# A change to a kernel

A Trainium2 kernel in raw Bass. Each change is traced through the code before it is run; then its result is given, and at the end why.

## The inputs

From the reference program:

~~~python
D_MODEL = 1024
BATCH = 1
SEQ = 1024
DEPTH = 1
DEC_BATCH = 8
DEC_SEQ = 8
PAST_LEN = 2048
PAGE_SIZE = 128
H_ATT = 8
DH_ATT = 64
H_IDX = 8
D_IDX = 64
TOPK_MAX = 256
Q_BLOCK = 128
LRU_W = 512
LRU_BLOCKS = 8
LRU_BS = LRU_W // LRU_BLOCKS
CONV_W = 4
LRU_C = 8.0
H_MEM = 4
DH_MEM = 128
N_MEM = 256
D_FF = 2816
N_BRANCH = 3
EPS = 1e-6
IN_SIZES = (H_ATT * DH_ATT, H_ATT * DH_ATT, H_ATT * DH_ATT, H_IDX * D_IDX, D_IDX, H_IDX,
            LRU_W, LRU_W, H_MEM * DH_MEM, N_BRANCH * D_MODEL)
D_IN = sum(IN_SIZES)
kernel_name = "hybrid_dsa_rglru_memxattn_macaron_step"
~~~

The reference program's inputs, by name, type and shape:

~~~text
x_prompt: float32 [1, 1024, 1024]
x_sample: float32 [8, 8, 1024]
cache_k: float32 [1, 160, 128, 8, 64]
cache_v: float32 [1, 160, 128, 8, 64]
cache_kidx: float32 [1, 160, 128, 64]
page_table: int32 [8, 16]
cache_mem_k: float32 [1, 8, 256, 4, 128]
cache_mem_v: float32 [1, 8, 256, 4, 128]
state_conv: float32 [1, 8, 3, 512]
state_h: float32 [1, 8, 512]
mem_prompt: float32 [1, 256, 1024]
norm_ffn1_g: float32 [1, 1024]
w_ffn1_in: float32 [1, 1024, 5632]
w_ffn1_out: float32 [1, 2816, 1024]
norm_mix_g: float32 [1, 1024]
w_in: float32 [1, 1024, 6728]
q_norm_g: float32 [1, 64]
k_norm_g: float32 [1, 64]
w_attn_o: float32 [1, 512, 1024]
conv_w: float32 [1, 4, 512]
conv_b: float32 [1, 512]
lru_wa: float32 [1, 8, 64, 64]
lru_ba: float32 [1, 512]
lru_wi: float32 [1, 8, 64, 64]
lru_bi: float32 [1, 512]
lru_lambda: float32 [1, 512]
w_lru_o: float32 [1, 512, 1024]
norm_mem_g: float32 [1, 1024]
w_mem_kv: float32 [1, 1024, 1024]
mem_q_norm_g: float32 [1, 128]
mem_k_norm_g: float32 [1, 128]
w_mem_o: float32 [1, 512, 1024]
w_out: float32 [1, 1024, 1024]
norm_ffn2_g: float32 [1, 1024]
w_ffn2_in: float32 [1, 1024, 5632]
w_ffn2_out: float32 [1, 2816, 1024]
~~~

## The kernel

This version passes the check below. Parts that the changes do not touch are left out, as marked.

~~~python
from contextlib import ExitStack, contextmanager
import numpy as np
import concourse.bass as bass
from concourse import mybir
F32 = mybir.dt.float32
F32R = mybir.dt.float32r
BF16 = mybir.dt.bfloat16
I32 = mybir.dt.int32
ALU = mybir.AluOpType
ACT = mybir.ActivationFunctionType
AX = mybir.AxisListType
P = 128
SEQ = 1024
DEC_B = 8
DEC_T = 8
NS = DEC_B * DEC_T
# ... lines 17 to 20 left out
H = 8
DH = 64
HD = H * DH
PAGE = 128
PAGES = 16
PAST = PAGE * PAGES
N_KEYS = PAST + DEC_T
TOPK = 256
H_MEM = 4
N_MEM = 256
# ... lines 31 to 51 left out
    def at(self, name, shape, dt, offset):
        self.n += 1
        return self.nc.alloc_sbuf_tensor_at(f"{name}_{self.n}", shape, dt, offset=offset)
# ... lines 55 to 57 left out
    def sem(name):
        given.append(nc.alloc_semaphore(name=name))
        return given[-1]
# ... lines 61 to 63 left out
AT_H = 16512
AT_W = AT_H + 2 * KT * NT * 4
AT_C = AT_W + 9 * 4096
AT_X = AT_C + 4096
AT_A = AT_X + KT * NT * 4
AT_END = 229344
AT_B = AT_END - 14592
def transposes_pe(pe, nc, jobs, ident, bank, ready, evicted, done):
    for n, job in enumerate(jobs):
        for sem, value in job["needs"]:
# ... lines 74 to 76 left out
        at = 0
        for src in job["src"]:
            rows, cols = src.shape
            mm = pe.transpose(bank[n % len(bank)][0:cols, at:at + rows], src, ident[0:rows, 0:rows])
            at += job.get("step", rows)
        mm.then_inc(done, 1)
def transposes_evict(eng, copy, jobs, which, bank, done, evicted):
    for n, job in enumerate(jobs):
        if n % 2 != which:
            continue
        eng.wait_ge(done, n + 1)
# ... lines 88 to 90 left out
        self.bank, self.x, self.chunks, self.gain, self.ones, self.hi, self.lo = bank, x, chunks, gain, ones, hi, lo
# ... lines 92 to 140 left out
        self.bank, self.x, self.gain, self.ones, self.hi, self.lo = bank, x, gain, ones, hi, lo
# ... lines 142 to 144 left out
        self.after = scratch + 2 * NT * 4
# ... lines 146 to 236 left out
def products(pe, out, w_hi, w_lo, a_hi, a_lo, ks, start, stop, flip=False):
    n = len(ks)
    for i, (kw, ka) in enumerate(ks):
        for j, (w, a) in enumerate(((w_hi, a_hi), (w_hi, a_lo), (w_lo, a_hi))):
            left, right = (a(ka), w(kw)) if flip else (w(kw), a(ka))
            mm = pe.matmul(out, left, right, start=(start and i == 0 and j == 0),
# ... lines 243 to 247 left out
        self.bank, self.norm, self.x, self.h_hi, self.h_lo = bank, norm, x, h_hi, h_lo
# ... lines 249 to 291 left out
    def unit(self, pe, i, u, before=None, after=None):
# ... lines 293 to 387 left out
        bank, sg, up, pr, rs = self.bank, self.sg, self.up, self.pr, self.norm.rs
# ... lines 389 to 440 left out
def decoder_step(nc, I, O):
    ctx = ExitStack()
    with ctx:
        mem = Memory(nc)
        bank_t = ctx.enter_context(nc.psum_tensor("bank", [P, 8, 512], F32))
        bank = [bank_t[:, b, :] for b in range(8)]
        h_hi = mem.at("h_hi", [P, KT, NT], F32R, AT_H)
        h_lo = mem.at("h_lo", [P, KT, NT], F32R, AT_H + KT * NT * 4)
        raw = mem.at("raw", [P, 3, 1024], F32, AT_W)
        w_hi = mem.at("w_hi", [P, 3, 1024], F32R, AT_W + 3 * 4096)
        w_lo = mem.at("w_lo", [P, 3, 1024], F32R, AT_W + 6 * 4096)
        x = mem.at("x", [P, KT, NT], F32, AT_X)
        ident = mem.at("ident", [P, P], F32, AT_C)
        ones = mem.at("ones", [P, P], F32, AT_C + 512)
        ones_half = mem.at("ones_half", [P, P], F32, AT_C + 1024)
        ident16 = mem.at("ident16", [P, P], BF16, AT_C + 1536)
        par = mem.at("par", [P, N_ROWS], F32, AT_C + 1792)
        def column(name, k=0, n=1):
            return par[:, ROWS[name] + k:ROWS[name] + k + n]
        misc = dict(cb=mem.at("cb", [P, P], F32, AT_C + 2208), cb16=mem.at("cb16", [P, P], BF16, AT_C + 2720),
                    t8=mem.at("t8", [P, DEC_T], F32, AT_C + 2976), cb8=mem.at("cb8", [NS, DEC_T], F32, AT_C + 3008),
                    b8=mem.at("b8", [NS, NS], F32, AT_C + 3040),
# ... lines 463 to 469 stand in the diff
        scratch = {name: dram(f"kept_{name}", (n, P, NT)) for name, n in
                   (("q", 4), ("k", 4), ("qm", 4), ("lx", 4), ("lg", 4), ("y", 4), ("g", 24))}
        with phase(nc) as sem:
            norm1 = RootedWhole(sem, mem, bank[6:8], x, column("g_ffn1", 0, KT), ones, h_hi, h_lo, "_ffn1",
                                AT_A + 36864, AT_END - 1024)
            feed1 = Feed(sem, mem, bank, norm1, x, h_hi, h_lo, raw, w_hi, w_lo, I["w_ffn1_in"][0], I["w_ffn1_out"][0],
                         "_ffn1")
            set_sp, set_pool, set_boxes, set_before, set_act, set_dve, set_constants = setup_and_feed(
                nc, sem, mem, bank, feed1, x, ident, ones, ones_half, ident16, par, misc, I)
            norm_mix = NormBehind(sem, mem, [bank[0], bank[1], bank[3]], feed1, x, column("g_mix", 0, KT), ones, h_hi,
                                  h_lo, "_mix", AT_END - 21504)
            mix_sp, mix_pool, mix_pe, mix_act, mix_dve, mix_after_down, mix_next = mixing_inputs(
                nc, sem, mem, bank, feed1, norm_mix, x, x_kept, h_hi, h_lo, raw, w_hi, w_lo, ident, I, O, scratch,
                bias, bias_s, rep, misc, column)
# ... lines 484 to 511 left out
        qT = mem.at("qT", [P, 4, NT], F32, AT_H)
# ... lines 513 to 516 left out
        rq = mem.at("rq", [P, 8, 12], F32, AT_B - 512)
        with phase(nc) as sem:
            keys_and_heads(nc, sem, mem, bank, ident, ones, column, raw, w_hi, w_lo, qT, kT, qmT, mkT, mv, rq, I, O,
                           scratch, mix_next)
        with phase(nc) as sem:
            attention(nc, sem, mem, bank, bank_t, ident, ident16, qT, kT, qmT, mkT, mv, rq, bias, bias_s, rep, I, O)
        with phase(nc) as sem:
# ... lines 524 to 527 left out
            mg_sp, mg_pool, mg_pe, mg_act, mg_dve, mg_before, mg_ring_free = merge(
                nc, sem, mem, bank, feed2, x, raw, w_hi, w_lo, qT, qmT, x_kept, I, scratch)
            res_sp, res_after_down, res_pe, res_act, res_dve = results(nc, sem, mem, bank, feed2, x, ident, O)
# ... lines 531 to 556 left out
def setup_and_feed(nc, sem, mem, bank, feed, x, ident, ones, ones_half, ident16, par, misc, I):
# ... lines 558 to 567 left out
    turned = sem("turned")
    evicted = [sem("evicted_act"), sem("evicted_dve")]
# ... lines 570 to 578 left out
    jobs = [dict(src=[prow[:, :]], dst=par[:, :], psum=lambda b: b[:, 0:N_ROWS],
                 needs=[(made, 3), (rows_loaded, 16 * (len(params) + 4))])]
    for t, (t0, w) in enumerate(TT):
        for half in range(2):
            jobs.append(dict(
                src=[xin[0:w, t, (4 * half + q) * P:(4 * half + q + 1) * P] for q in range(4)],
# ... lines 585 to 591 left out
    def turn(pe, n):
# ... lines 593 to 597 left out
        at = 0
        for src in job["src"]:
            rows, cols = src.shape
            mm = pe.transpose(slot(n)[0:cols, at:at + rows], src, ident[0:rows, 0:rows])
            at += rows
        mm.then_inc(turned, 1)
    def evict(eng, copy, n):
        job = jobs[n]
        eng.wait_ge(turned, n + 1)
        copy(job["dst"], job["psum"](slot(n))).then_inc(evicted[n % 2], 1)
    last_job = (6, 12, 18)
    def on_sp(sp):
        for r, n, src in params:
            sp.dma_start(prow[r:r + n, :], src).then_inc(rows_loaded, 16)
# ... lines 612 to 615 left out
    def on_pool(pool):
        pool.memset(ident[:, :], 0.0).then_inc(cleared, 1)
# ... lines 618 to 620 left out
        for m in (ident, ident16):
            pool.affine_select(out=m[:, :], in_=m[:, :], compare_op=ALU.not_equal, fill=1.0, base=0,
                               pattern=[[-1, P]], channel_multiplier=1).then_inc(made, 1)
    def boxes(pool):
# ... lines 625 to 632 left out
        pool.affine_select(out=b8v, in_=b8v, compare_op=ALU.is_ge, fill=0.0, base=0,
                           pattern=[[-8, DEC_B], [0, DEC_T]], channel_multiplier=1).then_inc(boxed, 1)
        pool.wait_ge(boxed, 1)
        pool.affine_select(out=b8v, in_=b8v, compare_op=ALU.is_ge, fill=0.0, base=7,
                           pattern=[[8, DEC_B], [0, DEC_T]], channel_multiplier=-1).then_inc(boxed, 1)
# ... lines 638 to 676 left out
    def constants(dve):
# ... lines 678 to 683 left out
        for e in range(2):
            dve.tensor_copy(misc["spread"][DH:DH + H, e * NS:(e + 1) * NS].rearrange("p (h t) -> p h t", h=H),
                            ident[DH:DH + H, DH:DH + H].unsqueeze(2).to_broadcast([H, H, DEC_T]))
        for e in range(2):
            rows = slice(e * NS, (e + 1) * NS)
            dve.tensor_reduce(t8[rows, :], ident[rows, rows].rearrange("p (b t) -> p t b", b=DEC_B), AX.X, ALU.add)
# ... lines 690 to 694 left out
def results(nc, sem, mem, bank, feed, x, ident, O):
    rows = mem.at("rows", [P, 9, D], F32, AT_H)
    turned, evicted = sem("y_turned"), sem("y_evicted")
# ... lines 698 to 702 left out
    def turn(pe, m):
# ... lines 704 to 707 left out
        for q in range(4):
            mm = pe.transpose(bank[m % 3][0:w, q * P:(q + 1) * P], x[:, 4 * half + q, t0:t0 + w], ident[:, :])
        mm.then_inc(turned, 1)
    def by_dve(m, eng):
        if m >= 10 and m % 2:
            eng.wait_ge(evicted_dve, (m - 10) // 2 + 1)
        else:
            eng.wait_ge(evicted, m + 1 if m < 10 else 10 + (m - 10) // 2 + 1)
# ... lines 716 to 727 left out
    def evict(eng, copy, m, sem_):
        t, half = divmod(m, 2)
        w = TT[t][1]
        eng.wait_ge(turned, m + 1)
# ... lines 732 to 748 left out
        self.bank, self.feed, self.x, self.gain, self.ones, self.hi, self.lo = bank, feed, x, gain, ones, hi, lo
# ... lines 750 to 826 left out
class Indexer:
    def __init__(self):
# ... lines 829 to 833 left out
        for i in self.order[:-1]:
            keys = (i + 1) * P
            mine = [(i, h, k0, min(512, keys - k0)) for h in range(H) for k0 in range(0, keys, 512)]
# ... lines 837 to 849 left out
def mixing_inputs(nc, sem, mem, bank, feed, norm, x, x_kept, h_hi, h_lo, raw, w_hi, w_lo, ident, I, O, scratch, bias, bias_s, rep, misc, column):
# ... lines 851 to 862 left out
    turn_of = {n: m for m, n in enumerate(staged)}
    at = AT_X
    def place(name, shape, dt, size):
        nonlocal at
        t = mem.at(name, shape, dt, at)
        at += (size + 31) // 32 * 32
        assert at <= AT_B
        return t
    stage = place("stage", [P, 2, 9 * P], F32, 2 * 9 * P * 4)
    S_s = place("S_s", [NS, PAST + DEC_T], F32, (PAST + DEC_T) * 4)
# ... lines 873 to 877 left out
    table = place("table", [1, DEC_B * PAGES], I32, DEC_B * PAGES * 4)
    qi_s = place("qi_s", [P, DEC_B, 2, H, DEC_T], F32, 2 * DEC_B * NS * 4)
# ... lines 880 to 885 left out
    qq = place("qq", [P, H, P], F32R, H * P * 4)
    kw_rows = place("kw_rows", [P, 9, DH + H], F32, 9 * (DH + H) * 4)
# ... lines 888 to 890 left out
    at_late = AT_X + 9216 + (PAST + DEC_T) * 4
# ... lines 892 to 898 left out
    xs = later("xs", [P, DEC_B, 3 + DEC_T], 88 * 4)
# ... lines 900 to 920 left out
    evicted = sem("mix_evicted")
# ... lines 922 to 936 left out
    def dst_of(n):
        kind, j, _ = units[n]
        s = turn_of[n] % 2
# ... lines 940 to 948 left out
    for n in staged:
        s = turn_of[n] % 2
# ... lines 951 to 974 left out
    def on_sp(sp):
        def store(n):
            for dst, src in dst_of(n):
                sp.dma_start(dst, src).then_inc(stored[turn_of[n] % 2], 16)
        for n in range(N + 3):
# ... lines 980 to 1016 left out
            if n - 3 in turn_of:
# ... lines 1018 to 1036 left out
    def on_pool(pool):
        def kidx_pages(job):
# ... lines 1039 to 1041 left out
            for g in range(4):
                at = b * PAGES + 4 * c + g
# ... lines 1044 to 1094 left out
    def on_pe(pe):
        def sample_turn(job):
# ... lines 1097 to 1101 left out
            for g in range(2):
                mm = pe.transpose(bank[7][:, g * P:(g + 1) * P],
                                  kx[:, job % 8, 2 * g:2 * g + 2, :].rearrange("p g d -> p (g d)"), ident[:, :])
            mm.then_inc(kx_turned, 1)
        def sample_dots(job):
            b = job % DEC_B
            pe.wait_ge(kx_copied, job + 1)
            if job == 0:
                pe.wait_ge(qi_placed, 2 * H)
# ... lines 1111 to 1129 left out
        def new_sum():
            pe.wait_ge(srelu, ix.sample_jobs + 1)
            pe.wait_ge(s_evicted, 4)
            for b in range(DEC_B):
                mm = pe.matmul(bank[5][0:NS, 0:DEC_T], wsel[0:NS, b, 0, :], relu_s[0:NS, 0, 8 * b:8 * b + 8],
# ... lines 1135 to 1147 left out
        def turn_v(n):
# ... lines 1149 to 1155 left out
            for g, (a, b) in enumerate(V_TILES):
                for t in range(a, b):
                    t0, w = TT[t]
                    mm = pe.transpose(bank[3 + g][0:w, (t - a) * P:(t - a + 1) * P], vt[:, j % 2, t0:t0 + w],
                                      ident[:, :])
                mm.then_inc(v_turned, 1)
        def turn_states():
            pe.wait_ge(state_in, 16)
            for j in range(LT):
                mm = pe.transpose(bank[7][:, j * 24:(j + 1) * 24], state[:, j * P:(j + 1) * P], ident[0:24, 0:24])
            mm.then_inc(state_turned, 1)
        def turn_tails():
            pe.wait_ge(scanned, LT)
            for j in range(LT):
                mm = pe.transpose(bank[6][0:36, j * P:(j + 1) * P], tail[:, j, :], ident[:, :])
# ... lines 1171 to 1183 left out
        for q, (n, c) in enumerate(order):
# ... lines 1185 to 1202 left out
            if n == EARLY and c == 0:
                pe.wait_ge(evicted, KW_DONE)
                for t, (a, rows) in enumerate(TT):
                    if t % 2 == 0 and t >= 4:
                        pe.wait_ge(kw_copied, t - 2)
                    pe.transpose(bank[3 + t % 4][0:rows, 0:P], kw[:, a:a + rows],
                                 ident[:, :]).then_inc(kw_turned, 1)
                pe.matmul(bank[7][:, 0:NS], misc["spread"][DH:DH + H, :],
                          kw[DH:DH + H, SEQ:NT], start=True, stop=True).then_inc(kw_turned, 1)
# ... lines 1212 to 1233 left out
    def on_act(act):
# ... lines 1235 to 1241 left out
        def v_rows(n):
            j, m = units[n][1], turn_of[n]
# ... lines 1244 to 1253 left out
        def evict(q):
# ... lines 1255 to 1258 left out
            src = bank[q % 3][:, 0:w]
            if kind == "kw":
                act.copy(kw[:, t0:t0 + w], src).then_inc(evicted, 1)
            elif kind == "qi":
                act.copy(qi[:, j, t0:t0 + w], src).then_inc(evicted, 1)
            elif kind == "lx":
                if j >= 1 and c == 0:
                    act.wait_ge(x_used, j)
                if c < 2:
                    act.copy(xp[:, 3 + t0:3 + t0 + w], src).then_inc(evicted, 1)
                else:
                    act.copy(xp[:, 3 + t0:LXT], bank[q % 3][:, 0:SEQ - t0]).then_inc(lx_there, 1)
                    act.copy(xs[:, :, 3:3 + DEC_T], bank[q % 3][:, SEQ - t0:w].rearrange("p (b t) -> p b t", b=DEC_B)
                             ).then_inc(evicted, 1)
            elif kind == "lg":
                if j >= 2 and c == 0:
                    act.wait_ge(y_done, j - 1)
                act.activation(gl[:, j % 2, t0:t0 + w], src, ACT.Gelu_apprx_tanh).then_inc(evicted, 1)
                act.wait_ge(evicted, q + 1)
                act.sem_inc(lg_there, 1)
            elif kind == "v":
                if j == 0 and c == 0:
                    act.wait_ge(summed, len(ix.jobs))
                act.copy(vt[:, j % 2, t0:t0 + w], src).then_inc(evicted, 1)
            else:
                m = turn_of[n]
# ... lines 1285 to 1287 left out
                if kind == "g":
                    act.activation(dst, src, ACT.Sigmoid).then_inc(evicted, 1)
                else:
                    act.copy(dst, src).then_inc(evicted, 1)
# ... lines 1292 to 1330 left out
        for q, (n, c) in enumerate(order):
# ... lines 1332 to 1339 left out
            if n == EARLY and c == 0:
                for t, (a, rows) in enumerate(TT):
                    act.wait_ge(kw_turned, t + 1)
                    act.copy(kw_rows[0:rows, t, :], bank[3 + t % 4][0:rows, 0:DH + H]).then_inc(kw_copied, 1)
# ... lines 1344 to 1356 left out
            if 0 <= s - 2 <= ix.sample_jobs and (s - 2) % DEC_B == DEC_B - 1 or s - 2 == ix.sample_jobs:
# ... lines 1358 to 1364 left out
                else:
                    act.copy(S_s[:, PAST:PAST + DEC_T], bank[5][0:NS, 0:DEC_T]).then_inc(s_evicted, 1)
# ... lines 1367 to 1394 left out
    def on_dve(dve):
        steps = [0]
        def after(ins):
            ins.then_inc(sel, 1)
# ... lines 1399 to 1402 left out
        scale = H ** -0.5 * DH ** -0.5
# ... lines 1404 to 1406 left out
        dve.tensor_scalar(kw_rows[:, 0:8, DH:DH + H], kw_rows[:, 0:8, DH:DH + H], scale, None,
# ... lines 1408 to 1433 left out
        for h in range(H):
            for half in range(2):
                rows = slice(half * DH, (half + 1) * DH)
                at_h = h % 2 * DH
                src = qi[at_h:at_h + DH, h // 2, SEQ:NT]
                dve.tensor_copy(qi_s[half * DH:(half + 1) * DH, :, half, h, :],
                                src.rearrange("p (b t) -> p b t", b=DEC_B)).then_inc(qi_placed, 1)
        n = [0]
        def then(ins):
            n[0] += 1
            ins.then_inc(step, 1)
# ... lines 1445 to 1468 left out
        def convolve(j):
# ... lines 1470 to 1477 left out
            for k in range(4):
                w = column("conv_w", 4 * k + j)
                src = ((conv[:, 0:SEQ], xp[:, k:k + SEQ]), (cs, xs[:, :, k:k + DEC_T]))
                for part, (dst, x_) in enumerate(src):
                    if k == 0:
                        ins = dve.tensor_scalar(dst, x_, w, column("conv_b", j), ALU.mult, ALU.add)
                    else:
                        ins = dve.scalar_tensor_tensor(dst, x_, w, dst, ALU.mult, ALU.add)
                    if k == 3 and part == 1:
                        ins.then_inc(conv_done, 1)
                    elif part == 0:
                        n[0] += 1
                        ins.then_inc(step, 1)
                    else:
                        then(ins)
            dve.tensor_copy(tail[:, j, 0:3], xp[:, SEQ:LXT])
            dve.tensor_copy(tail[:, j, 3:27].rearrange("p (b s) -> p b s", b=DEC_B),
                            xs[:, :, DEC_T:DEC_T + 3]).then_inc(x_used, 1)
# ... lines 1496 to 1499 left out
        def scan(j):
# ... lines 1501 to 1511 left out
            dve.tensor_copy(tail[:, j, 28:36], hh[:, SEQ:NT].rearrange("p (b t) -> p b t", b=DEC_B)[
                :, :, DEC_T - 1]).then_inc(scanned, 1)
# ... lines 1514 to 1519 left out
        def add_head(i, m):
# ... lines 1521 to 1524 left out
            if h == 0:
                ins = dve.tensor_scalar(dst, relu[:, m % 4, 0:w], weight, None, ALU.mult)
            else:
                dve.wait_ge(summed, m - (ix.of_block[i][-1] + 1 - ix.of_block[i][0]) // H + 1)
                ins = dve.scalar_tensor_tensor(dst, relu[:, m % 4, 0:w], weight, dst, ALU.mult, ALU.add)
            ins.then_inc(summed, 1)
# ... lines 1531 to 1536 left out
        def sample_bar():
            dve.wait_ge(s_evicted, 5)
            new = S_s[:, PAST:PAST + DEC_T]
# ... lines 1540 to 1546 left out
        for at_p, p in enumerate(ix.order):
            scores = S_s[:, :] if p == "S" else S[:, (p + 1) % 2, 0:(p + 1) * P]
            rows = NS if p == "S" else P
            following = add_jobs(ix.order[at_p + 1]) if at_p + 1 < len(ix.order) else []
            rounds = TOPK // 8
            for r_ in range(rounds):
                if steps[0]:
                    dve.wait_ge(sel, steps[0])
                after(dve.max(top8[0:rows, :], scores))
                dve.wait_ge(sel, steps[0])
                after(dve.match_replace(scores, top8[0:rows, :], scores, TAKEN))
                for f, args in between.get((p, r_), []):
                    f(*args)
                for f, args in following[len(following) * r_ // rounds:len(following) * (r_ + 1) // rounds]:
                    f(*args)
# ... lines 1562 to 1569 stand in the diff
        if n in (12, 21):
            norm.pe_sum(pe, (n - 12) // 9)
    return on_sp, on_pool, on_pe, on_act, on_dve, after_down, (N + 2) % 3
def keys_and_heads(nc, sem, mem, bank, ident, ones, column, raw, w_hi, w_lo, qT, kT, qmT, mkT, mv, rq, I, O, scratch, first_slot):
    tiles = [("k", j) for j in range(4)] + [("q", j) for j in range(4)] + [("qm", j) for j in range(4)]
    N, M = len(tiles), 8
    KR, QR = 8, 12
    at = AT_X + 8192
    def place(name, shape, dt, size):
        nonlocal at
        t = mem.at(name, shape, dt, at)
        at += (size + 31) // 32 * 32
        assert at <= AT_B - 512
        return t
    sq = place("hsq", [P, 2, NT], F32, 2 * NT * 4)
# ... lines 1585 to 1603 left out
    home = {"k": kT, "q": qT, "qm": qmT}
# ... lines 1605 to 1627 left out
    with nc.Block() as block:
# ... lines 1629 to 1688 left out
        def _(pe):
            def w(which, u):
                return lambda k: which[:, slot(u), k * P:(k + 1) * P]
            def keys(u):
# ... lines 1693 to 1727 left out
            def turn_keys(j):
                pe.wait_ge(k_normed, 3 * (j + 1))
                for g, (a, b) in enumerate(V_TILES):
                    if 3 * j + g >= 2:
                        pe.wait_ge(k_evicted, 3 * j + g - 1)
                    for t in range(a, b):
                        t0, w_ = TT[t]
                        mm = pe.transpose(bank[6 + (3 * j + g) % 2][0:w_, (t - a) * P:(t - a + 1) * P],
                                          kT[:, j, t0:t0 + w_], ident[:, :])
                    mm.then_inc(k_turned, 1)
            pe.wait_ge(m_scaled, 2)
            for g in range(4):
                for k in range(2):
                    for t in range(2):
                        at_ = (2 * g + k) * P
                        mm = pe.transpose(bank[3 + g][:, (2 * k + t) * P:(2 * k + t + 1) * P],
                                          m_n[:, t, at_:at_ + P], ident[:, :])
                mm.then_inc(m_turned, 1)
            pe.wait_ge(m_low, KT)
            keys(0)
# ... lines 1748 to 1750 left out
            for u in range(1, 4):
                keys(u)
# ... lines 1753 to 1776 left out
            for t, (t0, w_) in enumerate(TT[0:8]):
                mm = pe.transpose(bank[3][0:w_, t * QR:(t + 1) * QR], qs[:, t0:t0 + w_], ident[0:QR, 0:QR])
# ... lines 1779 to 1784 left out
            for t in range(2):
                for h in range(4):
                    mm = pe.transpose(bank[t][:, h * P:(h + 1) * P], mkT[:, h, t * P:(t + 1) * P], ident[:, :])
# ... lines 1788 to 1790 left out
        def _(act):
# ... lines 1792 to 1806 left out
            def copy_values(p):
                a, b = (0, 1) if slot(4 + 2 * p) < slot(5 + 2 * p) else (1, 0)
                for t in range(2):
                    act.wait_ge(ready, 4 + 2 * p + t + 1)
                    v = mv[:, t, 2 * p * P:(2 * p + 2) * P].rearrange("p (a c) -> p a c", a=2)
                    src = bank[6 + t][:, 0:2 * P].rearrange("p (a c) -> p a c", a=2)
                    if a == 0:
                        act.copy(v, src).then_inc(copied, 1)
                    else:
                        act.copy(v[:, 1, :], src[:, 0, :])
                        act.copy(v[:, 0, :], src[:, 1, :]).then_inc(copied, 1)
# ... lines 1818 to 1888 left out
        def _(dve):
# ... lines 1890 to 1910 left out
            dve.tensor_copy(spread_k[:, :, :].rearrange("r n (e p) -> r (n e) p", e=2),
                            ident[0:KR, 0:KR].unsqueeze(2).to_broadcast([KR, KR, DH])).then_inc(spreads, 1)
# ... lines 1913 to 1917 left out
            dve.tensor_copy(spread_q[:, 0:4, :].rearrange("r n (e p) -> r (n e) p", e=2),
                            ident[0:QR, 0:8].unsqueeze(2).to_broadcast([QR, 8, DH]))
            dve.tensor_copy(spread_q[:, 4:8, :],
                            ident[0:QR, 8:12].unsqueeze(2).to_broadcast([QR, 4, P])).then_inc(spreads, 1)
# ... lines 1922 to 1945 left out
                t = home[kind][:, j, SEQ:NT]
                dve.scalar_tensor_tensor(t, t, gains[:, 0:1] if kind == "q" else gains[:, 1:2],
                                         bank[4][:, n * NS:(n + 1) * NS], ALU.mult, ALU.mult).then_inc(q_normed, 1)
def par_columns(cols, j):
    return cols.rearrange("p (b k) -> p b k", k=LT)[:, :, j]
def attention_plan():
    jobs = []
    for i in (0, 7, 1, 6, 2, 5, 3, 4):
        jobs += [("att", i, h) for h in range(H)] + [("mem", i, h) for h in range(H_MEM)]
    slots = [
        [("kt", 0), ("kt", 1), ("kt", 2), ("kt", 3)],
        [("sc", 0), ("kt", 4), ("kt", 5), ("kt", 6), ("kt", 7)],
        [("sc", 1), ("kt", 8), ("kt", 9), ("kt", 10), ("kt", 11)],
        [("sc", 2), ("kt", 12), ("kt", 13), ("kt", 14), ("kt", 15)],
# ... lines 1960 to 1966 stand in the diff
        [],
    ]
    plan = []
    turns = 0
    def add(*entry):
        nonlocal turns
        turn = None
        if entry[0] in ("turn", "oturn", "kt", "pt", "mpt", "ot", "mot"):
            turn = turns
            turns += 1
        plan.append((entry, turn))
    n = len(jobs)
    for s in range(n + 2):
        if s < n:
            add("scores", s)
        if 0 <= s - 2:
            add("values", s - 2)
            kind, i, h = jobs[s - 2]
            if (kind, h) in (("att", H - 1), ("mem", H_MEM - 1)):
# ... lines 1986 to 1996 left out
def attention(nc, sem, mem, bank, bank_t, ident, ident16, qT, kT, qmT, mkT, mv, rq, bias, bias_s, rep, I, O):
    jobs, plan = attention_plan()
    at = AT_X + 8192
    def place(name, shape, dt, size):
        nonlocal at
        t = mem.at(name, shape, dt, at)
        at += (size + 31) // 32 * 32
        assert at <= AT_B - 512, (name, at - AT_B)
        return t
    KR, UP = 6, PAGES + 2
    kt4 = mem.at("kt4", [P, 2, 4, 512], F32, AT_H + 12 * NT * 4)
    v_ring = mem.at("v_ring", [P, UP, 512], F32, AT_W)
    vp = place("vp", [P, 8, 512], F32, 16384)
    k_ring = place("k_ring", [P, KR, 512], F32, KR * 2048)
# ... lines 2011 to 2019 stand in the diff
    om_ = place("om", [32, 512], F32, 2048)
    vn = place("vn", [DEC_T, 512], F32, 2048)
    mks = place("mks", [P, 4, N_MEM], F32, 4096)
    pm = place("pm", [32, N_MEM], F32, 1024)
    ptm = place("ptm", [P, 2, 32], F32, 256)
    stats = place("stats", [P, 16], F32, 64)
    nm, rsum, rinv, top = stats[:, 0:4], stats[:, 4:8], stats[:, 8:12], stats[:, 12:16]
    st = mem.at("st", [P, 8], F32, AT_C + 3552)
    table = mem.at("table2", [1, DEC_B * PAGES], I32, AT_C + 3584)
    turn_bank = [bank[4], bank[7]]
    table_in, vp_in = sem("table_in"), sem("vp_in")
    k_in = [sem(f"k_in{i}") for i in range(KR)]
    v_in = [sem(f"v_in{i}") for i in range(3)]
    vn_in = sem("vn_in")
    built0, built = sem("qbd_zero"), sem("qbd_built")
    scored, topped, maxed = sem("scored"), sem("topped"), sem("maxed")
    exped, inverted = sem("exped"), sem("inverted")
    valued, normed = sem("valued"), sem("normed")
# ... lines 2038 to 2044 stand in the diff
    use_of = {}
    for entry, _ in plan:
        if entry[0] in ("sc", "msc", "pv", "mpv"):
            use_of[entry] = len(use_of)
    def root(s):
        what, i, h = jobs[s]
        at_h = h if what == "att" else H + h
        return rq[:, i, at_h:at_h + 1]
    def wait_turn(eng, turn):
        eng.wait_ge(evicted[turn % 2], turn // 2 + 1)
    def last_turn(s):
        blocks = jobs[s][1] + 1 if jobs[s][0] == "att" else 2
        g = (blocks - 1) // 4 * 4
        return turn_of[("turn", s, g, blocks - g)]
    def turns_of(s):
        blocks = jobs[s][1] + 1 if jobs[s][0] == "att" else 2
        return [turn_of[("turn", s, g, min(4, blocks - g))] for g in range(0, blocks, 4)]
    def evict(eng, copy, me, entry, turn):
        if turn is None or turn % 2 != me:
            return
        b = turn_bank[me]
        eng.wait_ge(turned, turn + 1)
        kind = entry[0]
        if kind == "turn":
            _, s, g, w = entry
            if s >= 1:
                eng.wait_ge(valued, s)
            copy(pt[:, g:g + w, :], b[:, 0:w * P].rearrange("p (g n) -> p g n", n=P)).then_inc(evicted[me], 1)
        elif kind == "oturn":
            s = entry[1]
            dst = qT if jobs[s][0] == "att" else qmT
            i = jobs[s][1]
            copy(dst[:, :, i * P:(i + 1) * P], b.rearrange("p (g n) -> p g n", g=4)).then_inc(evicted[me], 1)
        elif kind == "kt":
            _, b_, u = entry
            if u < PAGES:
                g = u // 4
                if 4 * b_ + g >= 2:
                    older = (b_, g - 2) if g >= 2 else (b_ - 1, g + 2)
                    eng.wait_ge(used5, use_of[("sc", *older)] + 1)
                dst = kt4[:, g % 2, :, (u % 4) * P:(u % 4 + 1) * P]
            else:
                if b_ >= 1:
                    eng.wait_ge(used5, use_of[("msc", b_ - 1)] + 1)
                dst = mks[:, :, (u - PAGES) * P:(u - PAGES + 1) * P]
            copy(dst, b.rearrange("p (g n) -> p g n", g=4)).then_inc(evicted[me], 1)
        elif kind == "pt":
# ... lines 2092 to 2101 stand in the diff
            copy(ptm[:, :, :], b[:, 0:64].rearrange("p (g n) -> p g n", g=2)).then_inc(evicted[me], 1)
        elif kind == "ot":
# ... lines 2104 to 2112 stand in the diff
            src = b[:, 0:160].rearrange("p (j c) -> p j c", c=40)[:, :, 0:DEC_T]
            copy(qmT[:, :, SEQ + 8 * b_:SEQ + 8 * b_ + 8], src).then_inc(evicted[me], 1)
    with nc.Block() as block:
        @block.sync
        def _(sp):
            sp.dma_start(table[:, :], I["page_table"].rearrange("b g -> (b g)").rearrange(
                "(a n) -> a n", a=1)).then_inc(table_in, 16)
            sp.dma_start(vp[:, :, :], O["new_v_prompt"][0, 0].rearrange("(t p) h d -> p t (h d)", p=P)
                         ).then_inc(vp_in, 16)
            sp.wait_ge(table_in, 16)
            for b in range(DEC_B):
                pages = {}
                def page(u):
                    if u not in pages:
                        at = b * PAGES + u
                        pages[u] = sp.value_load(table[0:1, at:at + 1], min_val=0, max_val=I["cache_k"].shape[1] - 1)
                    return pages[u]
                def source(name, mem_name, u):
                    if u < PAGES:
                        return I[name][0][bass.ds(page(u), 1)].rearrange("a p h d -> p (a h d)")
                    return I[mem_name][0][b].rearrange("(t p) h d -> t p (h d)", p=P)[u - PAGES]
                for u in range(UP):
                    n = b * UP + u
                    if n >= KR:
                        before = divmod(n - KR, UP)
                        sp.wait_ge(turned, turn_of[("kt", *before)] + 1)
                    sp.dma_start(k_ring[:, n % KR, :], source("cache_k", "cache_mem_k", u)).then_inc(k_in[n % KR], 16)
                    if u == 0 and b >= 1:
                        sp.wait_ge(used5, use_of[("pv", b - 1)] + 1)
                        sp.wait_ge(used5, use_of[("mpv", b - 1)] + 1)
                    sp.dma_start(v_ring[:, u, :], source("cache_v", "cache_mem_v", u)).then_inc(v_in[u // 8], 16)
                    if u == 0:
                        sp.dma_start(vn[:, :], O["new_v_sample"][0][b].rearrange("t h d -> t (h d)")
# ... lines 2146 to 2152 stand in the diff
                for e in range(2):
                    h = 2 * j + e
# ... lines 2155 to 2161 stand in the diff
                pool.tensor_copy(qmbd[:, :, h, h * 8:h * 8 + 8],
                                 qmT[:, h, SEQ:NT].rearrange("p (b t) -> p b t", b=DEC_B)).then_inc(built, 1)
        @block.tensor
        def _(pe):
            for entry, turn in plan:
                kind, s = entry[0], entry[1]
                if turn is not None and turn >= 2:
                    wait_turn(pe, turn - 2)
                tb = turn_bank[turn % 2] if turn is not None else None
                if kind == "scores":
                    what, i, h = jobs[s]
                    b0 = 2 * (s % 2)
                    if s >= 2:
                        pe.wait_ge(exped, s - 1)
# ... lines 2176 to 2178 left out
                    else:
                        r = slice((h % 2) * DH, (h % 2) * DH + DH)
                        keys = (i + 1) * P
                        for c, k0 in enumerate(range(0, keys, 512)):
                            w = min(512, keys - k0)
# ... lines 2184 to 2186 left out
                            mm = pe.matmul(out, qT[r, h // 2, i * P:(i + 1) * P], kT[r, h // 2, k0:k0 + w],
                                           start=False, stop=True)
                    mm.then_inc(scored, 1)
                elif kind == "turn":
                    _, s, g, w = entry
                    pe.wait_ge(exped, s + 1)
                    for q in range(w):
                        mm = pe.transpose(tb[:, q * P:(q + 1) * P], pb[:, s % 2, (g + q) * P:(g + q + 1) * P],
                                          ident[:, :])
                    mm.then_inc(turned, 1)
                elif kind == "values":
# ... lines 2198 to 2204 left out
                    if what == "att":
                        for j in range(i + 1):
                            mm = pe.matmul(bank[6][:, h * DH:(h + 1) * DH], pt[:, j, :],
                                           vp[:, j, h * DH:(h + 1) * DH], start=(j == 0), stop=(j == i))
                    else:
                        for j in range(2):
                            mm = pe.matmul(bank[6][:, h * P:(h + 1) * P], pt[:, j, :], mv[:, j, h * P:(h + 1) * P],
                                           start=(j == 0), stop=(j == 1))
                    mm.then_inc(valued, 1)
                elif kind == "oturn":
                    pe.wait_ge(normed, s + 1)
                    for j in range(4):
                        mm = pe.transpose(tb[:, j * P:(j + 1) * P], o_sb[:, j * P:(j + 1) * P], ident[:, :])
                    mm.then_inc(turned, 1)
                elif kind == "kt":
                    n = s * UP + entry[2]
                    pe.wait_ge(k_in[n % KR], 16 * (n // KR + 1))
                    for j in range(4):
                        mm = pe.transpose(tb[:, j * P:(j + 1) * P], k_ring[:, n % KR, j * P:(j + 1) * P], ident[:, :])
                    mm.then_inc(turned, 1)
                elif kind == "sc":
                    _, b, g = entry
                    if use_of[entry]:
                        pe.wait_ge(freed5, use_of[entry])
                    if b == 0 and g == 0:
                        pe.wait_ge(built, 12)
                    w = 512 if g < 4 else DEC_T
                    if g < 4:
# ... lines 2233 to 2245 stand in the diff
                    pe.wait_ge(freed5, use_of[entry])
                    for u in (PAGES, PAGES + 1):
                        wait_turn(pe, turn_of[("kt", s, u)])
                    for h in range(H_MEM):
                        mm = pe.matmul(bank[5][0:32, 0:N_MEM], qmbd[:, s, h, :], mks[:, h, :], start=(h == 0),
# ... lines 2251 to 2279 stand in the diff
                elif kind == "ot":
                    pe.wait_ge(s_norm, s + 1)
                    pe.transpose(tb[:, 0:P], os_[:, :], ident[:, :]).then_inc(turned, 1)
                elif kind == "mpt":
                    pe.wait_ge(m_exp, s + 1)
                    for j in range(2):
                        mm = pe.transpose(tb[:, j * 32:(j + 1) * 32], pm[:, j * P:(j + 1) * P], ident[0:32, 0:32])
                    mm.then_inc(turned, 1)
                elif kind == "mpv":
                    pe.wait_ge(freed5, use_of[entry])
                    wait_turn(pe, turn_of[("mpt", s)])
                    pe.wait_ge(v_in[2], 32 * (s + 1))
                    for j in range(2):
                        mm = pe.matmul(bank[5][0:32, :], ptm[:, j, :], v_ring[:, PAGES + j, :], start=(j == 0),
                                       stop=(j == 1))
                    mm.then_inc(used5, 1)
                elif kind == "mot":
                    pe.wait_ge(m_norm, s + 1)
                    for j in range(4):
                        mm = pe.transpose(tb[:, j * 32:(j + 1) * 32], om_[:, j * P:(j + 1) * P], ident[0:32, 0:32])
                    mm.then_inc(turned, 1)
        @block.scalar
        def _(act):
            for entry, turn in plan:
                kind, s = entry[0], entry[1]
                evict(act, act.copy, 0, entry, turn)
                if kind == "exp":
                    what, i, h = jobs[s]
                    b0 = 2 * (s % 2)
                    keys = (i + 1) * P if what == "att" else N_MEM
                    act.wait_ge(maxed, s + 1)
                    if s >= 2:
                        act.wait_ge(turned, last_turn(s - 2) + 1)
                    if s >= 4:
                        act.wait_ge(inverted, s - 3)
                    act.activation(pb[:, s % 2, 0:keys], bank_t[:, b0:b0 + 2, :].rearrange("p b n -> p (b n)")[:, 0:keys],
                                   ACT.Exp, bias=nm[:, s % 4:s % 4 + 1], scale=root(s),
                                   accum_out=rsum[:, s % 4:s % 4 + 1]).then_inc(exped, 1)
                elif kind == "sc":
                    _, b, g = entry
# ... lines 2320 to 2326 stand in the diff
                    act.activation(ps[:, :], ps[:, :], ACT.Exp, bias=st[:, 0:1], accum_out=st[:, 1:2]).then_inc(s_exp, 1)
                elif kind == "msc":
                    act.wait_ge(m_max, s + 1)
                    if s >= 1:
                        act.wait_ge(turned, turn_of[("mpt", s - 1)] + 1)
                    act.activation(pm[:, :], bank[5][0:32, 0:N_MEM], ACT.Exp, bias=st[0:32, 3:4],
                                   accum_out=st[0:32, 4:5]).then_inc(m_exp, 1)
                    act.wait_ge(m_exp, s + 1)
# ... lines 2335 to 2343 stand in the diff
                if kind == "scores":
                    what, i, h = jobs[s]
                    b0 = 2 * (s % 2)
                    keys = (i + 1) * P if what == "att" else N_MEM
                    dve.wait_ge(scored, s + 1)
                    if s >= 4:
                        dve.wait_ge(exped, s - 3)
                    dve.tensor_reduce(top[:, s % 4:s % 4 + 1], bank_t[:, b0:b0 + 2, :].rearrange(
                        "p b n -> p (b n)")[:, 0:keys], AX.X, ALU.max, negate=True).then_inc(topped, 1)
                    dve.wait_ge(topped, s + 1)
                    dve.tensor_tensor(nm[:, s % 4:s % 4 + 1], top[:, s % 4:s % 4 + 1], root(s),
                                      ALU.mult).then_inc(maxed, 1)
                elif kind == "values":
                    what, i, h = jobs[s]
# ... lines 2358 to 2362 left out
                    if h == 0 and s >= 1:
                        dve.wait_ge(turned, turn_of[("oturn", s - 1)] + 1)
                    dve.tensor_scalar(o_sb[:, h * w:(h + 1) * w], bank[6][:, h * w:(h + 1) * w],
                                      rinv[:, s % 4:s % 4 + 1], None, ALU.mult).then_inc(normed, 1)
                elif kind == "soft":
# ... lines 2368 to 2370 left out
                    dve.tensor_reduce(st[:, 0:1], ps[:, :], AX.X, ALU.max, negate=True).then_inc(s_max, 1)
                elif kind == "scale":
# ... lines 2373 to 2375 left out
                    dve.tensor_scalar(ps[:, :], ps[:, :], st[:, 2:3], None, ALU.mult).then_inc(s_scaled, 1)
# ... lines 2377 to 2380 left out
                elif kind == "pv":
                    dve.wait_ge(used5, use_of[entry] + 1)
                    if s >= 1:
                        dve.wait_ge(turned, turn_of[("ot", s - 1)] + 1)
# ... lines 2385 to 2387 left out
                elif kind == "mpv":
# ... lines 2389 to 2392 left out
                    if s >= 1:
                        dve.wait_ge(turned, turn_of[("mot", s - 1)] + 1)
# ... lines 2395 to 2397 left out
def merge(nc, sem, mem, bank, feed, x, raw, w_hi, w_lo, qT, qmT, x_kept, I, scratch):
# ... lines 2399 to 2408 left out
    branches = [("w_attn_o", qT), ("w_mem_o", qmT), ("w_lru_o", oy)]
# ... lines 2410 to 2602 left out
OUTS = [("y_prompt", (1, SEQ, D)), ("y_sample", (DEC_B, DEC_T, D)), ("new_k_prompt", (1, 1, SEQ, H, DH)),
        ("new_v_prompt", (1, 1, SEQ, H, DH)), ("new_kidx_prompt", (1, 1, SEQ, DH)),
        ("new_mem_k_prompt", (1, 1, N_MEM, H_MEM, P)), ("new_mem_v_prompt", (1, 1, N_MEM, H_MEM, P)),
        ("new_conv_prompt", (1, 1, 3, LRU_W)), ("new_h_prompt", (1, 1, LRU_W)),
        ("new_k_sample", (1, DEC_B, DEC_T, H, DH)), ("new_v_sample", (1, DEC_B, DEC_T, H, DH)),
        ("new_kidx_sample", (1, DEC_B, DEC_T, DH)), ("new_conv_sample", (1, DEC_B, 3, LRU_W)),
# ... lines 2609 to 2620 left out
~~~

## The check

Each version is built for the chip and then run in the instruction-level simulator with its race detector on. The run must end, and the outputs must be finite and agree with the reference within bounds. A version can fail by a data race, a semaphore race, a deadlock, NaN or inf, wrong values, a read of memory that it has not written, or a refusal by the build. The simulator fills memory that was never written with NaN and refuses most reads of bytes that still belong to an earlier tile.

## Change 1, to the kernel above

~~~diff
--- before.py
+++ after.py
@@ -463,7 +463,7 @@
                     spread=mem.at("spread", [P, 2 * NS], F32, AT_C + 3296))
         bias = mem.at("bias", [P, 36 * P], BF16, AT_B)
         bias_s = mem.at("bias_s", [NS, PAST + DEC_T], BF16, AT_B + 9216)
-        rep = mem.at("rep", [NS, DEC_B, NS], BF16, AT_B + 9216 + 4128)
+        rep = mem.at("rep", [NS, DEC_B * NS + 16], BF16, AT_B + 9216 + 4128)
         def dram(name, shape):
             return nc.dram_tensor(name, shape, F32, kind="Internal").ap()
         x_kept = dram("x_kept", (P, KT, NT))
@@ -1562,8 +1562,9 @@
             dve.wait_ge(sel, steps[0])
             dst = bias_s[:, :] if p == "S" else bias[:, bias_at(p):bias_at(p + 1)]
             after(dve.tensor_scalar(dst, scores, BARRED * 1.25, BIG, ALU.is_gt, ALU.mult))
+        dve.memset(rep[:, DEC_B * NS:DEC_B * NS + 16], 0.0)
         for b in range(DEC_B):
-            dve.tensor_scalar(rep[:, b, :].rearrange("p (h t) -> p h t", h=H),
+            dve.tensor_scalar(rep[:, b * NS:(b + 1) * NS].rearrange("p (h t) -> p h t", h=H),
                               t8[0:NS, :].unsqueeze(1).to_broadcast([NS, H, DEC_T]), b8[:, 8 * b:8 * b + 1], None,
                               ALU.mult)
     def after_down(pe, n):
@@ -1960,7 +1961,7 @@
         [("sc", 3), ("sc", 4)],
         [("soft",), ("kt", 16), ("kt", 17)],
         [("scale",), ("msc",)],
-        [("pt", 0), ("pt", 1), ("pt", 2)],
+        [("pt", 0), ("pt", 1), ("pt", 2), ("pt", 3), ("pt", 4)],
         [("pv",), ("mpt",)],
         [("mpv",), ("ot",)],
         [("mot",)],
@@ -2011,9 +2012,9 @@
     pb = place("pb", [P, 2, SEQ], F32, 8192)
     pt = place("pt", [P, 8, P], F32, 4096)
     ps = place("ps", [P, PAST + DEC_T], F32, (PAST + DEC_T) * 4)
-    own = place("own", [P, NS], F32, NS * 4)
-    pts = place("pts", [P, PAGES + 1, NS], F32, (PAGES + 1) * NS * 4)
-    qbd = place("qbd", [P, DEC_B, 4, NS], F32, 8192)
+    pts = place("pts", [P, (PAGES + 1) * NS + 16], F32, ((PAGES + 1) * NS + 16) * 4)
+    qbd = place("qbd", [P, DEC_B * 4 * NS + 16], F32, 8192 + 64)
+    qbd4 = qbd[:, 0:DEC_B * 4 * NS].rearrange("p (b j n) -> p b j n", b=DEC_B, j=4)
     qmbd = place("qmbd", [P, DEC_B, 4, 32], F32, 4096)
     o_sb = place("o_sb", [P, 512], F32, 2048)
     os_ = place("os", [P, P], F32, P * 4)
@@ -2038,7 +2039,7 @@
     turned = sem("turned2")
     evicted = [sem("turn_act"), sem("turn_dve")]
     used5, freed5 = sem("used5"), sem("freed5")
-    s_scaled, own_made = sem("s_scaled"), sem("own_made")
+    s_scaled, tail_clear = sem("s_scaled"), sem("tail_clear")
     s_max, s_exp, s_inv, s_norm = sem("s_max"), sem("s_exp"), sem("s_inv"), sem("s_norm")
     m_max, m_exp, m_inv, m_norm = sem("m_max"), sem("m_exp"), sem("m_inv"), sem("m_norm")
     turn_of = {entry: turn for entry, turn in plan if turn is not None}
@@ -2092,10 +2093,13 @@
             _, b_, g = entry
             if b_ >= 1:
                 eng.wait_ge(used5, use_of[("pv", b_ - 1)] + 1)
-            if g < 2:
-                copy(pts[:, 8 * g:8 * g + 8, :], b.rearrange("p (g n) -> p g n", n=NS)).then_inc(evicted[me], 1)
+            if g < 4:
+                copy(pts[:, 4 * g * NS:(4 * g + 4) * NS].rearrange("p (g j c) -> p g j c", g=4, j=4),
+                     b.rearrange("p (g j c) -> p g j c", g=4, j=4)[:, :, :, 0:16]).then_inc(evicted[me], 1)
             else:
-                copy(pts[0:DEC_T, PAGES, :], b[0:DEC_T, 0:NS]).then_inc(evicted[me], 1)
+                eng.wait_ge(tail_clear, 1)
+                copy(pts[0:DEC_T, PAGES * NS:(PAGES + 1) * NS].rearrange("p (j c) -> p j c", j=4),
+                     b[0:DEC_T, 0:P].rearrange("p (j c) -> p j c", j=4)[:, :, 0:16]).then_inc(evicted[me], 1)
         elif kind == "mpt":
             if entry[1] >= 1:
                 eng.wait_ge(used5, use_of[("mpv", entry[1] - 1)] + 1)
@@ -2104,9 +2108,8 @@
             b_ = entry[1]
             for e in range(2):
                 r, at = slice(e * DH, (e + 1) * DH), SEQ + 8 * b_
-                src = b[r, 0:96].rearrange("p (j c) -> p j c", c=32)[:, :, 8 * e:8 * e + DEC_T]
-                copy(qT[r, 0:3, at:at + 8], src)
-                ins = copy(qT[r, 3, at:at + 8], b[r, 112 + 8 * e:120 + 8 * e])
+                src = b[r, 0:P].rearrange("p (j c) -> p j c", c=32)[:, :, 8 * e:8 * e + DEC_T]
+                ins = copy(qT[r, :, at:at + 8], src)
             ins.then_inc(evicted[me], 1)
         elif kind == "mot":
             b_ = entry[1]
@@ -2146,7 +2149,7 @@
                                      ).then_inc(vn_in, 16)
         @block.gpsimd
         def _(pool):
-            pool.memset(qbd[:, :, :, :], 0.0).then_inc(built0, 1)
+            pool.memset(qbd[:, :], 0.0).then_inc(built0, 1)
             pool.memset(qmbd[:, :, :, :], 0.0).then_inc(built0, 1)
             pool.wait_ge(built0, 2)
             for j in range(4):
@@ -2155,7 +2158,7 @@
                     r = slice(e * DH, (e + 1) * DH)
                     if h:
                         pool.wait_ge(built, h)
-                    pool.tensor_copy(qbd[r, :, j, h * 8:h * 8 + 8],
+                    pool.tensor_copy(qbd4[r, :, j, h * 8:h * 8 + 8],
                                      qT[r, j, SEQ:NT].rearrange("p (b t) -> p b t", b=DEC_B)).then_inc(built, 1)
             pool.wait_ge(built, H)
             for h in range(H_MEM):
@@ -2233,13 +2236,13 @@
                         for u in range(4 * g, 4 * g + 4):
                             wait_turn(pe, turn_of[("kt", b, u)])
                     for j in range(4):
-                        a = min(16 * j, 32)
-                        pe.matmul(bank[5][32 * j:32 * j + 32, 0:w], rep[:, b, a:a + 32],
+                        a = b * NS + 16 * j
+                        pe.matmul(bank[5][32 * j:32 * j + 32, 0:w], rep[:, a:a + 32],
                                   bias_s[:, g * 512:g * 512 + w], start=True, stop=False, tile_position=(0, 32 * j))
                     for j in range(4):
-                        a = min(16 * j, 32)
+                        a = (4 * b + j) * NS + 16 * j
                         keys = kt4[:, g % 2, j, :] if g < 4 else kT[:, j, SEQ + 8 * b:SEQ + 8 * b + 8]
-                        mm = pe.matmul(bank[5][32 * j:32 * j + 32, 0:w], qbd[:, b, j, a:a + 32], keys, start=False,
+                        mm = pe.matmul(bank[5][32 * j:32 * j + 32, 0:w], qbd[:, a:a + 32], keys, start=False,
                                        stop=True, tile_position=(0, 32 * j))
                     mm.then_inc(used5, 1)
                 elif kind == "msc":
@@ -2251,29 +2254,29 @@
                                        stop=(h == 3))
                     mm.then_inc(used5, 1)
                 elif kind == "pt":
-                    pe.wait_ge(own_made, 1)
                     pe.wait_ge(s_scaled, s + 1)
                     g = entry[2]
-                    if g < 2:
-                        for q in range(8):
-                            k = 8 * g + q
-                            mm = pe.matmul(tb[:, q * NS:(q + 1) * NS], ps[:, k * P:(k + 1) * P], own[:, :],
-                                           start=True, stop=True)
+                    if g < 4:
+                        for q in range(4):
+                            k = 4 * g + q
+                            mm = pe.transpose(tb[:, q * P:(q + 1) * P], ps[:, k * P:(k + 1) * P], ident[:, :])
                     else:
-                        mm = pe.matmul(tb[0:DEC_T, 0:NS], ps[:, PAST:PAST + DEC_T], own[:, :], start=True, stop=True)
+                        mm = pe.transpose(tb[0:DEC_T, 0:P], ps[:, PAST:PAST + DEC_T], ident[:, :])
                     mm.then_inc(turned, 1)
                 elif kind == "pv":
                     pe.wait_ge(freed5, use_of[entry])
-                    for g in range(3):
+                    for g in range(5):
                         wait_turn(pe, turn_of[("pt", s, g)])
+                    if s == 0:
+                        pe.wait_ge(tail_clear, 1)
                     pe.wait_ge(v_in[0], 128 * (s + 1))
                     pe.wait_ge(v_in[1], 128 * (s + 1))
                     pe.wait_ge(vn_in, 16 * (s + 1))
                     for k in range(PAGES + 1):
                         for j in range(4):
-                            a = min(16 * j, 32)
-                            left, right = (pts[:, k, a:a + 32], v_ring[:, k, j * P:(j + 1) * P]) if k < PAGES else \
-                                (pts[0:DEC_T, k, a:a + 32], vn[:, j * P:(j + 1) * P])
+                            a = k * NS + 16 * j
+                            left, right = (pts[:, a:a + 32], v_ring[:, k, j * P:(j + 1) * P]) if k < PAGES else \
+                                (pts[0:DEC_T, a:a + 32], vn[:, j * P:(j + 1) * P])
                             mm = pe.matmul(bank[5][32 * j:32 * j + 32, 0:P], left, right, start=(k == 0),
                                            stop=(k == PAGES), tile_position=(0, 32 * j))
                     mm.then_inc(used5, 1)
@@ -2320,7 +2323,7 @@
                     w = 512 if g < 4 else DEC_T
                     act.wait_ge(used5, use_of[entry] + 1)
                     if b >= 1:
-                        act.wait_ge(turned, turn_of[("pt", b - 1, 2)] + 1)
+                        act.wait_ge(turned, turn_of[("pt", b - 1, 4)] + 1)
                     act.copy(ps[:, g * 512:g * 512 + w], bank[5][:, 0:w]).then_inc(freed5, 1)
                 elif kind == "soft":
                     act.wait_ge(s_max, s + 1)
@@ -2335,9 +2338,7 @@
                     act.sem_inc(freed5, 1)
         @block.vector
         def _(dve):
-            dve.tensor_copy(own[:, 0:48].rearrange("p (j c) -> p j c", c=16),
-                            ident[:, 0:96].rearrange("p (j c) -> p j c", c=32)[:, :, 0:16])
-            dve.tensor_copy(own[:, 48:NS], ident[:, 112:P]).then_inc(own_made, 1)
+            dve.memset(pts[:, PAGES * NS:(PAGES + 1) * NS + 16], 0.0).then_inc(tail_clear, 1)
             for entry, turn in plan:
                 kind, s = entry[0], entry[1]
                 evict(dve, dve.tensor_copy, 1, entry, turn)
~~~

### Trace

1. The diff, hunk by hunk.
 - `rep` goes from [NS, 8, 64] to a flat [NS, 528] BF16 tensor at the same address.
 - The mixing phase adds a DVE memset of `rep[:, 512:528]`, and the fill loop uses flat indices.
 - The plan slot for `pt` has five entries instead of three.
 - `own` is gone. `pts` is flat, 1104 columns. `qbd` is flat, 2064 columns, with a 4-D view `qbd4`.
 - Semaphore `own_made` becomes `tail_clear`.
 - `pt` eviction copies 16 of every 32 columns. `ot` eviction is one copy per half `e`.
 - Pool's memset and copies use the new names.
 - `sc` and `pv` use `a = block*64 + 16*j` instead of `min(16*j, 32)`. `pt` uses transposes, and `pv` waits for five turns plus `tail_clear`.
 - ACT's `sc` wait names pt 4. DVE's opening copies become one memset of `pts[:, 1024:1104]`.

2. Space in `attention`. NT is 1088, so AT_W = 16512 + 2·8·1088·4 = 86144, AT_C = 123008, AT_X = 127104 and `place` starts at 135296. In bytes:
 - vp 16384, k_ring 12288, pb 8192, pt 4096, ps 8224: 49184.
 - pts 4416, qbd 8256, qmbd 4096, o_sb 2048, os 512: 68512.
 - om 2048, vn 2048, mks 4096, pm 1024, ptm 256, stats 64: 78048.

 The end is 213344, and the limit AT_B − 512 is 214752 − 512 = 214240. It fits, 128 bytes below the old sum, since `own` gave back 256 and the two tails took 64 each.

3. Space for `rep`. It starts at AT_B + 13344 and takes 528·2 = 1056 bytes, ending at AT_B + 14400, below AT_END = AT_B + 14592. The 32 new bytes lie at AT_END − 224 to −192. The first norm is given the address `AT_END - 1024`, which the old `rep`, from −1248 to −224, already covered. The new memset comes after every selection round on DVE. What the norm places there, and its accesses, are in left-out lines. Nothing printed places a live tensor in those 32 bytes.

4. Does the j = 3 slice run out of its block in `sc`? For `rep`, a = 64b + 48, so the slice is 64b+48 to 64b+80, and its last 16 columns belong to sample b+1. At b = 7 it is 496 to 528, the exact width, and those last 16 columns are the ones the memset zeroed. For `qbd`, a = (4b+3)·64 + 48. At b = 0 this is 240 to 272, so columns 256 to 271 hold sample 1's heads 0 and 1. At b = 7 it is 2032 to 2064, with a tail zeroed by `pool.memset(qbd[:, :], 0.0)`. All are written: PE waits `built` ≥ 12 at b = 0, g = 0, and 12 covers eight head copies and four memory copies.

5. What do those foreign columns do? Rows 112..127 of bank 5 get sample b+1's queries against sample b's keys, plus that sample's bias. Each matmul output row depends on its own stationary column, so rows 96..111 (heads 6 and 7, now first in the quadrant) are untouched. The foreign rows go through max, exp and scale row by row and stay finite: after the max is subtracted, the largest exponent is 0. The question becomes whether anything reads them later.

6. The `pt` path. `pe.transpose(tb[:, q * P:(q + 1) * P], ps[:, k * P:(k + 1) * P], ident[:, :])` puts score rows 0..127 in columns. The four outputs fill 512 columns, one bank. The evictor takes `[:, :, :, 0:16]` of 32-wide groups: columns 0–15, 32–47, 64–79, 96–111. These are the real rows, heads 2j and 2j+1, landing at `pts` column 64k + 16j. The foreign rows are dropped here. For g = 4, input [128, 8] gives output [8, 128], and the copy writes partitions 0..7 of columns 1024..1087. Operands are fp32 throughout, SBUF into PSUM; the copies are on ACT or DVE, which may read PSUM.

7. `pv` overrun. For j = 3 and k = 0 the slice is 48..80, reaching page 1's columns 64..79. At k = 15 it is 1008..1040, reading the PAGES block on all 128 partitions, where the copy writes only 0..7. Is the rest written? `dve.memset(pts[:, PAGES * NS:(PAGES + 1) * NS + 16], 0.0)` covers columns 1024..1103 on every partition. At k = 16 the slice is 1072..1104 on partitions 0..7; its last 16 columns are the memset tail. No unwritten byte is read.

8. Ordering of that memset. The g = 4 evictor, whichever engine it is, executes `eng.wait_ge(tail_clear, 1)` before overwriting; PE waits on it at s = 0, and later samples follow on the same queue. One increment against waits for 1: no other increment can meet them.

9. WAR on `pts`. Each eviction for b ≥ 1 waits for `used5` past `("pv", b_ - 1)`, and `used5` is attached to the last matmul. The Trainium skill states that matmuls complete in program order, so all slices, overruns included, have been read. On the other side, `for g in range(5): wait_turn(...)` holds `pv` until all blocks are present.

10. WAR on `ps`. ACT's `sc` for sample b waits `turn_of[("pt", b - 1, 4)] + 1`, the last reader. Left at 2 it would have named an earlier reader; it was moved.

11. Can five turns in one slot lock up? Take turns T..T+4. PE at T+2 waits for the eviction of T, which ACT or DVE performs at that plan entry. That eviction needs `turned` T+1 and pv of b−1, both earlier on PE, and for g = 4 a memset done at DVE's start. Nothing later in the plan is needed. Two more turns per sample keep bank parity. Slots of five entries were already present. The interleaving lines 1986–1996 are left out.

12. Removed waits. `own_made` guarded only `own`; `ident` comes from the first phase. `s_scaled` still orders `ps` before the transposes.

13. `ot`. Output row 32j + 8e + t is head 2j+e, token t. `os_` transposed gives column 32j + 8e + t, and the source `b[r, 0:P]` in four groups of 32 at 8e..8e+8 matches for j = 3 too. Destination `qT[r, :, at:at+8]` is [64, 4, 8], the source shape. The unused rows of `os_` are finite and not copied.

14. Bank 5 accumulation. Each j writes its own 32-partition quadrant with its own start matmul, M = 32 as before, so no start clears another quadrant's bits.

15. Forecast. No fault was found. The riskiest new access is the j = 3 slice of `pts` at k = 15 and 16, closed by the DVE memset of columns 1024..1103 with its `tail_clear` waits. The residual doubt is the 32 bytes added to `rep`, and left-out uses of `rep` or `qbd` by the old shape.

Verdict before the run: it passes the check (chance of passing: 89 in 100).

### Result

The version passed the check. It also gave the right result on a Trainium2 chip.

## Why change 1 passed

A near version read memory that it had not written, or went out of bounds:

~~~text
RuntimeError: Attempt to read data for sbuf tensor pts_106_13245 (id: 111) accessed memory that's potentially conflicting with
  - m_hi_94_12494 (line 54, 
~~~

From that version to this one:

~~~diff
--- before.py
+++ after.py
@@ -2098,4 +2098,5 @@
                      b.rearrange("p (g j c) -> p g j c", g=4, j=4)[:, :, :, 0:16]).then_inc(evicted[me], 1)
             else:
+                eng.wait_ge(tail_clear, 1)
                 copy(pts[0:DEC_T, PAGES * NS:(PAGES + 1) * NS].rearrange("p (j c) -> p j c", j=4),
                      b[0:DEC_T, 0:P].rearrange("p (j c) -> p j c", j=4)[:, :, 0:16]).then_inc(evicted[me], 1)
@@ -2338,5 +2339,5 @@
         @block.vector
         def _(dve):
-            dve.memset(pts[:, (PAGES + 1) * NS:(PAGES + 1) * NS + 16], 0.0).then_inc(tail_clear, 1)
+            dve.memset(pts[:, PAGES * NS:(PAGES + 1) * NS + 16], 0.0).then_inc(tail_clear, 1)
             for entry, turn in plan:
                 kind, s = entry[0], entry[1]
~~~

The risky place is the `pv` slice for j = 3, which runs 16 columns past its own block. At k = 15 it is `pts[:, 1008:1040]` on all 128 partitions, so it enters the PAGES block, columns 1024..1039. The g = 4 copy writes that block only on `pts[0:DEC_T, ...]`, eight partitions. The line that keeps it right is `dve.memset(pts[:, PAGES * NS:(PAGES + 1) * NS + 16], 0.0)`: columns 1024..1103, every partition, and PE waits on `tail_clear` at s = 0.

The near version's memset began at `(PAGES + 1) * NS`, column 1088. That left columns 1024..1039 on partitions 8..127 unwritten in this phase, still holding an older tensor. The message reports a read of `pts` conflicting with `m_hi`. It does not name the reader; the k = 15, j = 3 matmul is likely.

Once widened, the memset overlaps the bytes that the g = 4 evictor writes, so `eng.wait_ge(tail_clear, 1)` was added to order the two. Dropping that wait alone was not run.

The rule, from the check and the message, is that every byte of a matmul operand like this one must have been written under its own tensor, even where the result is discarded. The stale values would reach only rows 112..127, which the `ot` copy does not take; the near version on a chip was not run.

The trace in hindsight. Step 7 decided it: it recomputed 1008..1040, asked whether partitions past 7 are written, and closed that with the memset; step 8 closed the ordering against the evictor. Recounted: 213344 against 214240, 1104 and 2064 columns, `rep` ending at AT_B + 14400. Steps 3 and 11 rested partly on left-out lines, the first norm's use of `AT_END - 1024` and the plan's interleaving. The pass settles both for the simulator: no conflict over the 32 bytes added to `rep`, no deadlock from five turns in one slot. The version also gave the right result on the chip.

To carry over. When a slice is allowed to run past its block into a neighbour whose result is discarded, check that the neighbour's columns are written on every partition the operand spans, not only on those its useful data fills. If a clear is widened for this, check that it is ordered before the later partial write to the same bytes.
